# A change to a kernel

A Trainium2 kernel in raw Bass. Each change is traced through the code before it is run; then its result is given, and at the end why.

## The inputs

From the reference program:

~~~python
D_MODEL = 1024
BATCH = 1
SEQ = 256
DEPTH = 1
CONV_A_WIDTH = 512
CONV_A_K = 3
DN_HEADS = 8
DN_DK = 128
DN_DV = 128
DN_CONV_K = 5
CHUNK = 64
DN_QK = DN_HEADS * DN_DK
DN_VW = DN_HEADS * DN_DV
N_BRANCH = 2
D_FF = 2816
N_MOD = 9
EPS = 1e-6
SPLIT_SIZES = (
    CONV_A_WIDTH,
    CONV_A_WIDTH,
    CONV_A_WIDTH,
    2 * DN_QK + DN_VW,
    DN_VW,
    4 * DN_HEADS,
    N_BRANCH * D_MODEL,
)
IN_COLS = sum(SPLIT_SIZES)
SPLIT_OFFSETS = tuple(int(v) for v in np.cumsum(SPLIT_SIZES)[:-1])
DEPTH_2 = 2
N_META = 16
RMS_EPS = 1e-6
D_FF_2 = 4 * D_MODEL
N_EVEN = (DEPTH_2 + 1) // 2
N_ODD = DEPTH_2 // 2
RWKV_HEAD = 64
RWKV_WIDTH = D_MODEL // 2
RWKV_HEADS = RWKV_WIDTH // RWKV_HEAD
DECAY_RANK = 64
ICLR_RANK = 64
GATE_RANK = 128
GN_EPS = RWKV_HEAD * 1e-5
POOL_WIDTH = D_MODEL - RWKV_WIDTH
POOL_WINDOWS = (2, 4, 8, 16)
POOL_GROUPS = len(POOL_WINDOWS)
POOL_GROUP_W = POOL_WIDTH // POOL_GROUPS
EVEN_IN = SHIFT_WIDTH + POOL_WIDTH
DIFF_HEADS = 8
SUBLN_EPS = 1e-5
def setup_inputs(seed=0):
    out = dict(first_inputs(seed))
    for name, value in second_inputs(seed + 1).items():
        if name != "x":
            out[name + "_2"] = value
    return out
def setup_inputs(seed=0):
    import zlib
    import numpy as np
    out = dict(_drawn_inputs(seed))
    spreads = {}
    factors = {'norm_ffn1': 4.367,
     'dn_norm': 35.334,
     'norm_ffn2': 29.41,
     'ev_w_up_2': 2.985,
     'ev_a0_2': 3.246,
     'ev_k_k_2': 102.653,
     'ev_ln_b_2': 3.651,
     'norm_mix': 3.01}
    for name, (base, spread) in spreads.items():
        noise = np.random.default_rng([zlib.crc32(name.encode()), seed]).standard_normal(out[name].shape)
        drawn = base * np.exp(spread * noise) if base else spread * noise
        out[name] = __import__('jax').numpy.asarray(drawn.astype(out[name].dtype))
    for name, factor in factors.items():
        out[name] = (out[name] * factor).astype(out[name].dtype)
    return out
~~~

## The kernel

This version passes the check below. Parts that the changes do not touch are left out, as marked.

~~~python
from contextlib import ExitStack
import numpy as np
import concourse.bass as bass
from concourse import mybir
F32 = mybir.dt.float32
F32R = mybir.dt.float32r
ALU = mybir.AluOpType
ACT = mybir.ActivationFunctionType
AX = mybir.AxisListType
P = 128
D = 1024
DT = D // P
T1 = 256
META = 16
T2 = T1 + META
# ... lines 16 to 19 left out
HEADS = 8
SLAB_K = 8
SLAB_N = 256
RING = 4
LANDED = 16
# ... lines 25 to 48 left out
class Section:
    def __init__(self, name, pairs, kts, pick, rs=1, taker="dve", ada0=None, flat=False):
        self.name, self.pairs, self.kts, self.pick, self.rs = name, pairs, kts, pick, rs
        self.g = len(kts)
        self.ada0, self.flat = ada0, flat
        self.taker, self.r0, self.s0, self.o0, self.t0, self.other = taker, 0, 0, 0, 0, None
class Plan:
    def __init__(self):
        self.sections = []
        self.raw = []
        self.s = self.o = 0
        self.taken = {"act": 0, "dve": 0}
    def add(self, sec, between=()):
        sec.r0, sec.s0, sec.o0 = len(self.raw), self.s, self.o
        sec.t0 = self.taken[sec.taker]
# ... lines 64 to 80 left out
def by_cols(name, kts, layer=0, c0=0):
# ... lines 82 to 103 left out
    return pick
EV_ORDER = (6, 2, 3, 0, 1, 4, 5)
# ... lines 106 to 112 stand in the diff
ADA_IN_MIX = (UPFRONT + BESIDE_UP) // 2
ADA_LATE = UPFRONT + BESIDE_UP + BESIDE_CA
# ... lines 115 to 117 left out
def make_plan():
# ... lines 119 to 123 left out
    S = {}
    def add(name, pairs, pick, kts=K8, between=(), **kw):
        S[name] = plan.add(Section(name, pairs, kts, pick, **kw), between)
# ... lines 127 to 140 left out
    late = ADA_SLABS - ADA_LATE
# ... lines 142 to 159 left out
    for r, (sec, n, g) in enumerate(plan.raw):
# ... lines 161 to 180 left out
def rope():
# ... lines 182 to 184 left out
def constants():
# ... lines 186 to 198 left out
    place, cols, at0 = {}, [], 0
# ... lines 200 to 214 left out
def build(nc, t, plan, S, const_cols, place):
    with ExitStack() as ctx:
        def sb(name, shape, dt=F32, c=ctx):
            return c.enter_context(nc.sbuf_tensor(name, shape, dt))
# ... lines 219 to 236 left out
        raw = sb("raw", [P, RING, SLAB_K, SLAB_N])
        w_at = nc.sbuf_base
        w_hi = sb("w_hi", [P, 2, SLAB_K, SLAB_N], F32R)
        w_lo = sb("w_lo", [P, 2, SLAB_K, SLAB_N], F32R)
# ... lines 241 to 243 left out
        x_hi = sb("x_hi", [P, DT, T2], F32R)
        x_lo = sb("x_lo", [P, DT, T2], F32R)
# ... lines 246 to 256 left out
        stat = sb("stat", [P, 4, T2])
        root_junk = sb("root_junk", [P, 1])
        c_act = sb("c_act", [P, DT])
        banks = [ctx.enter_context(nc.psum_tensor(f"bank{i}", [P, 512], F32)) for i in range(8)]
        def const(name, rows=P):
            a, b = place[name]
            return cst[0:rows, a:b]
# ... lines 264 to 274 left out
        raw_used = sem("raw_used")
        hi_done = sem("hi_done")
        slab_done = sem("slab_done")
        act_took = sem("act_took")
        dve_took = sem("dve_took")
# ... lines 280 to 284 left out
        def link(eng, who, ins):
            steps[who] += 1
            ins.then_inc(step[who], 1)
            eng.wait_ge(step[who], steps[who])
# ... lines 289 to 358 left out
        def act_pairs(act, sec, take, peeled=1, ahead=False, whole=True):
# ... lines 360 to 371 left out
        def dve_pairs(dve, sec, take, between=None, ahead=False, whole=True):
# ... lines 373 to 386 left out
        def keep_busy(stationary, moving, times, bank=7):
            for _ in range(times):
                nc.tensor.matmul(banks[bank][:, 0:moving.shape[-1]], stationary, moving, start=True, stop=True)
        def pe_pairs(pe, sec, xh, xl, L, after=None, norm=None, tile_ready=None, U=2, busy=0, begun=(), by_tiles=False, busy_bank=7, lead=None):
# ... lines 391 to 433 left out
        KA = SLAB // ADA_N
        def dve_ada(dve, blk, b, half, r, r_at, landed, k0=0, k1=KA, odd=stat_odd):
# ... lines 436 to 469 left out
        norm_count, mid_count, lo_count, hi_count, add_count = [0], [0], [0], [0], [0]
        n_add = sem("n_add")
        n_sq, n_sum, n_ms, n_y, n_mid, n_hi, n_lo = (sem(x) for x in ("n_sq", "n_sum", "n_ms", "n_y", "n_mid", "n_hi", "n_lo"))
        def root_tables(act):
            nc.scalar.activation(root_junk[:], col("eps_row", 0), ACT.Abs_reciprocal_sqrt)
        def inverse_root(dve, act_wait, act_done, ms, y, tmp, out, ms_wait=None, between=None):
# ... lines 476 to 483 left out
        class Norm:
            def __init__(self, src, L, a_cols, b_cols=None, prep=None, dst=None, add_to=None, folded=False):
# ... lines 486 to 494 left out
            def square(self, act, u, sq):
                nc.scalar.activation(sq[:, 2 * u:2 * u + 2], self.src[:, 2 * u:2 * u + 2], ACT.Square).then_inc(n_sq, 1)
# ... lines 497 to 502 left out
                        nc.tensor.matmul(banks[6][:, 0:self.L], const("ones"), sq[:, k], start=k == 0, stop=False)
                pe.wait_ge(n_sq, 4 * self.q + u + 1)
                for k in (2 * u, 2 * u + 1):
                    mm = nc.tensor.matmul(banks[6][:, 0:self.L], const("ones"), sq[:, k], start=k == 0, stop=k == DT - 1)
# ... lines 507 to 516 left out
            def root_on_act(self, act, L=None):
                self.rooted_on_act, L = True, L or self.L
                sums = banks[6][:, 0:L]
                act.wait_ge(n_sum, self.q + 1)
                nc.scalar.activation(stat[:, 1, 0:L], sums, ACT.Abs_reciprocal_sqrt, bias=col("eps_row", 0), scale=1.0 / D).then_inc(n_y, 1)
                nc.scalar.activation(stat[:, 0, 0:L], sums, ACT.Identity, bias=col("eps_row", 0), scale=1.0 / D).then_inc(n_ms, 1)
            def root_on_dve(self, dve):
                self.rooted_on_dve, L = True, self.L
                inverse_root(dve, n_y, self.q + 1, stat[:, 0, 0:L], stat[:, 1, 0:L], stat[:, 2, 0:L], stat[:, 3, 0:L], n_ms)
            def on_act(self, act, mid=None, between=None, between_at=0):
# ... lines 527 to 537 left out
            def on_dve(self, dve, mid=None):
# ... lines 539 to 558 left out
            def wait_tile(self, eng, k):
                eng.wait_ge(n_lo, self.lo0 + k + 1)
            def wait_scaled(self, eng, k):
                eng.wait_ge(n_mid, self.mid0 + k + 1)
        class LateNorm(Norm):
            def __init__(self, src, L, a_cols):
                Norm.__init__(self, src, L, a_cols)
                self.add0 = add_count[0]
                add_count[0] += 3
            def on_act(self, act, mid=None, between=None):
                for k in range(DT):
                    nc.scalar.activation(x_of(self.L)[0][:, k, 0:self.L], self.src[:, k], ACT.Identity, bias=0.0, scale=self.a_cols(k)).then_inc(n_hi, 1)
            def on_dve(self, dve, mid=None):
                for k in range(DT):
                    dve.wait_ge(n_hi, self.hi0 + k + 1)
                    nc.vector.scalar_tensor_tensor(out=x_of(self.L)[1][:, k, 0:self.L], in0=self.src[:, k], scalar=self.a_cols(k),
                                                   in1=x_of(self.L)[0][:, k, 0:self.L].bitcast(F32), op0=ALU.mult, op1=ALU.subtract).then_inc(n_lo, 1)
# ... lines 576 to 578 left out
            def add_squares(self, dve, sq, n):
                half = (4, 2, 1)[n]
                if n:
                    dve.wait_ge(n_add, self.add0 + n)
                else:
                    dve.wait_ge(n_sq, 4 * self.q + 4)
                nc.vector.tensor_tensor(sq[:, 0:half], sq[:, 0:half], sq[:, half:2 * half], ALU.add).then_inc(n_add, 1)
            def one_total(self, pe, sq):
                pe.wait_ge(n_add, self.add0 + 3)
                nc.tensor.matmul(banks[6][:, 0:self.L], const("ones"), sq[:, 0], start=True, stop=True).then_inc(n_sum, 1)
            def squared_on_dve(self, dve, rr):
# ... lines 590 to 595 stand in the diff
                    out=scale_col[:], in0=mod[:, 8 * scale:8 * scale + 8], scalar=1.0, in1=col(w_name, 0, 8), op0=ALU.add, op1=ALU.mult))
            return (lambda k: scale_col[:, k:k + 1]), (lambda k: mod[:, 8 * shift + k:8 * shift + k + 1]), prep
        h1 = h[:, :, META:T2]
        norm_ffn1 = Norm(h1, T1, *modulation("norm_ffn1", 0, 1))
# ... lines 600 to 617 left out
        def opening_dve(dve):
            dve.wait_ge(vec_in, 16)
            dve.wait_ge(c_ready, 1)
            def slab(a):
                blk, half = a // 2, a % 2
                dve_ada(dve, blk, blk % 2, half, a, a, LANDED * (a // RING + 1), odd=odd0[0][:])
# ... lines 624 to 650 left out
        class Chain:
            def __init__(self, tag):
                self.p_zero, self.p_ready, self.p_done, self.yu_ready, self.y_half, self.y_mid, self.y_done, self.whole_zero, self.whole_diag, self.whole_done = (
                    sem(f"{x}_{tag}") for x in ("p_zero", "p_ready", "p_done", "yu_ready", "y_half", "y_mid", "y_done", "whole_zero", "whole_diag", "whole_done"))
                self.grown = {"p": 0, "y": 0, "yu": 0, "mid": 0, "diag": 0, "whole": 0, "zero": 0, "clear": 0, "half": 0}
        class Inverse:
            def __init__(self, a_t, x, y, prod, whole, nh, C, flip, on, p_banks=(0, 1), y_banks=(4, 5)):
# ... lines 658 to 810 left out
            def __init__(self, parts, store):
                self.pairs = [(sec, n) for sec, pairs in parts for n in pairs]
                self.store = store
                self.done = {"pe": 0, "act": 0, "dve": 0}
                self.t0 = self.pairs[0][0].t0
            def slab(self, p):
                sec, n = self.pairs[p]
                return sec, 0, numbers(sec, None, 0, n, 0)
# ... lines 819 to 865 left out
            def on_dve(self, dve, upto):
                for m in range(self.done["dve"], upto):
                    if m % 4 == 3 and m // 4 + 2 < len(self.pairs):
                        split_lo(dve, self.slab(m // 4 + 2))
                self.done["dve"] = upto
        def swiglu(ups, down, gate, norm, then, first=False):
# ... lines 872 to 888 left out
                    def _(sp):
                        if first:
                            opening_sp(sp)
                        load_to(sp, down.r0 + 12 + RING)
# ... lines 893 to 908 left out
                        def square(i, u, U):
                            taken(act, down, None, u, 0)
                            then.square(act, u, sq)
# ... lines 912 to 1021 left out
        half_done, half_took, spilled = sem("half_done"), sem("half_took"), sem("spilled")
# ... lines 1023 to 1037 left out
            def _(sp):
                sp.dma_start(w_ba[:], t["w_ba"]).then_inc(small, 16)
                sp.dma_start(heads_row[:], t["heads"]).then_inc(small, 16)
                load_to(sp, S["qkv"].r0 + 12 + RING)
# ... lines 1042 to 1232 left out
                nc.tensor.matmul(banks[6][:, 256:288], const("ones")[0:1], heads_row[:].rearrange("p a b c -> p (a b c)"),
                                 start=True, stop=True).then_inc(ba_sem, 1)
# ... lines 1235 to 1248 left out
                                mm = nc.tensor.matmul(banks[6][:, 32 + 16 * d + 8 * c:40 + 16 * d + 8 * c], const("ones"), g_log[:, c, d], start=True, stop=True)
# ... lines 1250 to 1256 left out
                                mm = nc.tensor.matmul(banks[7][:, at0:at0 + 1], k_sq[:, m % 2, j, c * P:(c + 1) * P], const("ones")[:, 0:1], start=True, stop=True)
# ... lines 1258 to 1293 left out
            def _(sp):
                load_to(sp, S["gates1"].r0 + 1 + RING)
# ... lines 1296 to 1420 left out
            def _(pool):
                pool.wait_ge(a_done, 4)
                inverse[0].clear(pool)
                inverse[0].on_pool(pool)
                pool.wait_ge(a_done, 8)
                inverse[1].clear(pool)
                inverse[1].on_pool(pool)
# ... lines 1428 to 1603 left out
            def _(sp):
                sp.wait_ge(spilled, 16 * 8)
                sp.dma_start(four(zt[:]), stored_tiles(0)).then_inc(z_in, 16)
                sp.dma_start(four(gate[:, 0:DT]), stored_tiles(4)).then_inc(gate_in, 16)
                load_to(sp, S["w_out"].r0 + 4 + RING)
            @block.scalar
            def _(act):
                def square(n):
                    if n >= 2:
                        act.wait_ge(on_sum, n - 1)
                    nc.scalar.activation(osq[:, 2 * (n % 2):2 * (n % 2) + 2], o_sum[:, 2 * n:2 * n + 2], ACT.Square)
                    nc.scalar.activation(qsq[:, 2 * (n % 2):2 * (n % 2) + 2], q_t[:, 2 * n:2 * n + 2], ACT.Square, scale=0.128).then_inc(on_sq, 1)
# ... lines 1616 to 1664 left out
                    nc.tensor.matmul(out, const("ones"), osq[:, 2 * (n % 2):2 * (n % 2) + 2], start=True, stop=False)
                    nc.tensor.matmul(out, const("ones"), qsq[:, 2 * (n % 2):2 * (n % 2) + 2], start=False, stop=True).then_inc(on_sum, 1)
# ... lines 1667 to 1739 left out
        def g_row(layer, k):
            return lambda ft: col("norm_g_2", (layer * 4 + k) * DT + ft)
        class BothNorms(Norm):
            def __init__(self, sq_both, sq_meta, n_sq2):
                Norm.__init__(self, h, T2, None, folded=True)
                add_count[0] += 2
                self.sq_both, self.sq_meta, self.n_sq2 = sq_both, sq_meta, n_sq2
# ... lines 1747 to 1757 left out
                        nc.tensor.matmul(banks[5][:, 0:META], const("ones"), self.sq_meta[:, k], start=k == 0, stop=k == DT - 1)
# ... lines 1759 to 1762 left out
                    nc.tensor.matmul(banks[6][:, 0:T1], const("ones"), sq[:, k], start=k == 0, stop=False)
                for k in (0, 1):
                    nc.tensor.matmul(banks[5][:, META:T2], const("ones"), self.sq_both[:, k], start=k == 0, stop=False)
                pe.wait_ge(n_sq, 4 * self.q + 4)
                for k in (6, 7):
                    mm = nc.tensor.matmul(banks[6][:, 0:T1], const("ones"), sq[:, k], start=False, stop=k == DT - 1)
# ... lines 1769 to 1771 left out
                    nc.tensor.matmul(banks[5][:, META:T2], const("ones"), self.sq_both[:, k], start=False, stop=k == DT - 1)
# ... lines 1773 to 1781 left out
            def on_act(self, act, mid, between):
                self.root_on_act(act, T1)
                between()
                act.wait_ge(q["ms2"], 1)
                nc.scalar.activation(stat[:, 1], stat[:, 0], ACT.Abs_reciprocal_sqrt, bias=col("eps_row", 0)).then_inc(q["y2"], 1)
                Norm.on_act(self, act, mid)
# ... lines 1788 to 1840 left out
        with nc.Block() as block:
            @block.sync
            def _(sp):
                sp.dma_start(w_up[:], t["ev_ups"][:, 0]).then_inc(q["ev_small"], 16)
                sp.dma_start(g_up[:], t["ev_ups"][:, 1]).then_inc(q["ev_small"], 16)
                load_to(sp, S["ev_u"].r0 + 2 + RING)
# ... lines 1847 to 1960 left out
            def _(pe):
# ... lines 1962 to 1979 left out
                def beside_u(i, n, U):
                    if n == 0:
                        pe.wait_ge(q["kk_ms"], 1)
                        pe.wait_ge(q["sh_done"], VAL2 + 1)
                        for c in range(3):
                            C = min(P, T2 - c * P)
# ... lines 1986 to 2037 left out
        with nc.Block() as block:
            @block.sync
            def _(sp):
                sp.dma_start(pool_wc[:], t["pool_w"]).then_inc(m["pw"], 16)
# ... lines 2042 to 2218 left out
            def _(act):
                def square(c):
                    C = min(P, T2 - c * P)
                    act.wait_ge(m["d2"], c + 1)
                    if c:
                        act.wait_ge(m["ms"], c)
                    nc.scalar.activation(dev2[0:C], dev[0:C, c], ACT.Square).then_inc(m["d2_sq"], 1)
                def root(c):
                    C = min(P, T2 - c * P)
# ... lines 2228 to 2233 left out
                def outputs(c):
                    C = min(P, T2 - c * P)
# ... lines 2236 to 2272 left out
            def _(dve):
# ... lines 2274 to 2331 left out
                def solved(c):
                    C = min(P, T2 - c * P)
                    dve.wait_ge(m["ww"], c + 1)
                    nc.vector.tensor_copy(w_r[0:C], banks[1][0:C]).then_inc(m["ww_out"], 1)
                def right_side(c):
                    C = min(P, T2 - c * P)
                    dve.wait_ge(m["rr"], c + 1)
                    nc.vector.tensor_copy(rhs_r[0:C], banks[0][0:C]).then_inc(m["rr_out"], 1)
                def centred(c):
                    C = min(P, T2 - c * P)
# ... lines 2342 to 2346 left out
                def variance(c):
                    C = min(P, T2 - c * P)
# ... lines 2349 to 2351 left out
                def normed(c):
                    C = min(P, T2 - c * P)
# ... lines 2354 to 2441 left out
        def plain(sec, xh, xl, dst, before=None, norm=None, then=None, L=T2, store=None, begun=()):
            late_then = isinstance(then, LateNorm)
            with ExitStack() as c, nc.Block() as block:
                uid[0] += 1
                tile = lambda name, n=L: sb(f"{name}{uid[0]}", [P, DT, n], c=c)
                mid = tile("mid", before.L if before else L) if before or norm else None
                sq = tile("sq") if norm else None
                @block.sync
                def _(sp):
                    load_to(sp, sec.r0 + sec.pairs * sec.g + RING)
                    if store:
                        store(sp, norm)
# ... lines 2454 to 2477 left out
                def _(dve):
                    if before:
                        before.on_dve(dve, mid)
                    dve_pairs(dve, sec, lambda i, u, U: norm.fold(dve, u, sq) if norm else None)
                    if norm:
                        norm.on_dve(dve, mid)
                @block.tensor
                def _(pe):
# ... lines 2486 to 2490 left out
                    if then and not late_then:
                        for u in range(4):
                            then.total(pe, u, sq)
        def mixer_out(sec, layer, tag, hs, L, xh=x_hi, xl=x_lo, begun=()):
            with ExitStack() as c:
                out = sb(f"mixed{tag}", [P, DT, L], c=c)
                norm, then = Norm(out, L, g_row(layer, 1), add_to=hs, folded=True), LateNorm(hs, L, g_row(layer, 2))
# ... lines 2498 to 2509 stand in the diff
                hid_lo = sb(f"mh_lo{layer}", [P, FF2T, pitch], F32R, c)[:, :, 0:L]
                relu = sb(f"relu{layer}", [P, 2, 2, L], c=c)
                sq = sb(f"relu2{layer}", [P, 2, 2, L], c=c)
                mid = over_x[:, 1, :, 0:L]
                s_sq, s_hi, s_lo = (sem(f"{x}{layer}") for x in ("mlp_sq", "mlp_hi", "mlp_lo"))
                with nc.Block() as block:
                    @block.sync
                    def _(sp):
                        load_to(sp, down.r0 + down.pairs * down.g + RING)
                        if store:
                            store(sp, norm)
                    @block.scalar
                    def _(act):
# ... lines 2523 to 2537 left out
                        act_pairs(act, up, take, ahead=True, whole=False)
                        split_hi_ahead(act, down)
                        take(None, up.pairs - 1, 1)
                        def square(i, u, U):
                            taken(act, down, None, u, 0)
# ... lines 2543 to 2549 stand in the diff
                    @block.vector
                    def _(dve):
                        dve.sem_inc(s_lo, 2)
                        before.on_dve(dve)
                        def low_part(i, u, U):
                            b, n = u % 2, at(i, U, u)
                            dve.wait_ge(s_hi, n + 1)
                            nc.vector.tensor_tensor(hid_lo[:, bass.ds(n * 2, 2)], sq[:, b], hid_hi[:, bass.ds(n * 2, 2)].bitcast(F32), ALU.subtract).then_inc(s_lo, 1)
                            if i is None and u == 14:
                                before.squared_on_dve(dve, rr[:])
                        def add_squares(i, u, U):
                            if i is None and u == 13:
                                before.add_squares(dve, squares, 0)
                            if i is None and u == 14:
                                before.add_squares(dve, squares, 1)
                                before.add_squares(dve, squares, 2)
# ... lines 2566 to 2568 left out
                        def scaled(i, u, U):
                            norm.fold(dve, u, squares)
                            outputs_ready(dve, down, None, u, 0)
                            for j in range(2):
# ... lines 2573 to 2579 stand in the diff
                            if i is None and u == 14:
                                before.one_total(pe, squares)
# ... lines 2582 to 2601 stand in the diff
        v_at = sb("v_at", [P, 3, HEADS, P], c=at_)
        by_sin = sb("by_sin", [P, 2, 2, T2], c=at_)
        turning = sb("turning", [P, P + 2 * T2], c=at_)
        rotate, cos_t, sin_t = turning[:, 0:P], turning[:, P:P + T2], turning[:, P + T2:P + 2 * T2]
        prob = sb("prob", [P, 2, 2, T2], c=at_)
# ... lines 2607 to 2612 stand in the diff
        lam_row = sb("lam_row", [1, 4, 64], c=at_)
# ... lines 2614 to 2620 stand in the diff
        names = ("sq", "sum", "ms", "y", "mid", "hi", "lo")
        b_ = {n: sem("b_" + n) for n in names}
        GROUPS, UNITS, STREAMED = 4, 2 * HEADS, 12
        units = [(head, qt) for head in range(HEADS) for qt in range(2)]
        woven = [S[f"od_{x}{g}"] for g in range(GROUPS) for x in "qkv"] + [S["od_out"]]
        slots = range(-4, UNITS + 6)
# ... lines 2627 to 2632 stand in the diff
        def score_banks(n):
            return (4, 5) if n > STREAMED and n % 2 else (2, 3)
# ... lines 2635 to 2638 left out
        def slab(p):
            return woven[p], 0, numbers(woven[p], None, 0, 0, 0)
        def target(g, kind, j):
            return q_at[:, 2 * g + j] if kind == 0 else k_at[:, 2 * g + j]
        def kept(kind):
# ... lines 2644 to 2649 left out
        with nc.Block() as block:
            @block.sync
            def _(sp):
                sp.dma_start(turning[:], t["turning"]).then_inc(a["turn"], 16)
                sp.dma_start(lam_row[:], t["od_lambda_2"]).then_inc(a["lam"], 16)
                load_to(sp, S["od_out"].r0 + 1 + RING)
            @block.tensor
            def _(pe):
                def quarter(m):
                    p, j, k0 = m // 4, m // 2 % 2, 4 * (m % 2)
                    sec, _, (r, r_at, s, s_at, _) = slab(p)
                    cols = kept(p % 3)
                    if m % 4 == 0:
                        pe.wait_ge(raw_used, r + 1 + RING)
                        if p == 0:
                            keep_busy(w_hi[:, s_at % 2, 0, 0:P], w_hi[:, s_at % 2, 1], FIRST_BUSY)
                    if k0 == 0 and p:
                        if j:
                            taken(pe, woven[p - 1], None, 0, 0)
                        else:
                            pe.wait_ge(a["half_took"], p)
# ... lines 2671 to 2677 stand in the diff
                        nc.tensor.matmul(out, hi, x_lo[:, k, cols], start=False, stop=False)
# ... lines 2679 to 2684 stand in the diff
                    if kind:
                        pe.wait_ge(a["rope"], 4 * g + 2)
                    elif g:
                        pe.wait_ge(a["v_out"], 2 * g)
                    n = T2 - kept(kind).start
                    for j in range(2):
                        pe.wait_ge(a["by_sin"], 4 * g + 2 * kind + j + 1)
                        nc.tensor.matmul(banks[4 + j][:, 0:n], rotate, by_sin[:, kind, j, 0:n], start=True, stop=True).then_inc(a["rot"], 1)
                def rows_of_values(g):
                    half_took = 3 * g + 3
# ... lines 2695 to 2706 left out
                def scores(n):
                    head, qt, C, K = dims(n)
# ... lines 2709 to 2718 left out
                def transposed_weights(n):
                    head, qt, C, K = dims(n)
# ... lines 2721 to 2727 left out
                def weighted_values(n):
                    head, qt, C, K = dims(n)
# ... lines 2730 to 2748 left out
                    nc.tensor.matmul(sum_bank(g)[:].rearrange("p (j n) -> p j n", j=2), const("ones"), asq[:], start=True, stop=True).then_inc(b_["sum"], 1)
# ... lines 2750 to 2762 left out
                for s in slots:
# ... lines 2764 to 2767 left out
                        scores(s)
                    if s in SUMMED:
# ... lines 2770 to 2775 stand in the diff
                        transposed_weights(s - 2)
# ... lines 2777 to 2787 left out
                        begin_out()
# ... lines 2789 to 2794 stand in the diff
                def turn_products(g, kind, j):
                    p = 3 * g + kind
                    half_ready(dve, p, j)
                    if g == 0 and kind == 0 and j == 0:
# ... lines 2799 to 2808 stand in the diff
                    for j in range(2):
                        dve.wait_ge(a["rot"], 4 * g + 2 * kind + j + 1)
                        if j:
                            taken(dve, woven[p], None, 0, 0)
                        else:
                            dve.wait_ge(a["half_took"], p + 1)
                        y = target(g, kind, j)
                        nc.vector.tensor_tensor(y, y, banks[4 + j][:, 0:n], ALU.add).then_inc(a["rope"], 1)
                def unit(n):
                    now, before = 0 <= n < UNITS, 0 <= n - 1 < UNITS
                    if now:
                        head, qt, C, K = dims(n)
                        b = n % 2
                        two = [banks[x] for x in score_banks(n)]
# ... lines 2823 to 2827 left out
                    if before:
                        _, _, C1, K1 = dims(n - 1)
                        b1 = (n - 1) % 2
                        m_ = smx[0:C1, b1]
                    if now:
                        dve.wait_ge(step["dve"], masked)
                        for comp in range(2):
# ... lines 2835 to 2841 stand in the diff
                        dve.wait_ge(step["dve"], inverse)
                        weight = mark("dve", nc.vector.tensor_tensor(m_[:, 8:9], m_[:, 7:8], lam[0:C1], ALU.mult))
                        if n >= 3:
                            dve.wait_ge(u_["tr"], n - 2)
                        first = mark("dve", nc.vector.tensor_scalar(attn[0:C1, b1, 0:K1], prob[0:C1, b1, 0, 0:K1], m_[:, 6:7], None, ALU.mult))
                    if before:
                        dve.wait_ge(step["dve"], max(first, weight))
                        nc.vector.scalar_tensor_tensor(out=attn[0:C1, b1, 0:K1], in0=prob[0:C1, b1, 1, 0:K1], scalar=m_[:, 8:9], in1=attn[0:C1, b1, 0:K1],
                                                       op0=ALU.mult, op1=ALU.add).then_inc(u_["attn"], 1)
# ... lines 2851 to 2853 left out
                def normed(g):
                    inverse_root(dve, b_["y"], g + 1, art[:, g % 2], art[:, 2 + g % 2], art[:, 4], art[:, 5])
                    nc.vector.scalar_tensor_tensor(out=both(o_at, g), in0=both(o_at, g), scalar=sub_w[:], in1=art[:, 5], op0=ALU.mult, op1=ALU.mult).then_inc(b_["mid"], 1)
# ... lines 2857 to 2874 stand in the diff
                        if i == 2:
# ... lines 2876 to 2880 left out
                        mean_square(SUMMED[s])
# ... lines 2882 to 2894 stand in the diff
                    for group in ROOTED.get(s - 2, ()):
                        low(group)
            @block.scalar
            def _(act):
# ... lines 2899 to 2901 left out
                def copy_values(g, j):
                    half_ready(act, 3 * g + 2, j)
                    if g:
                        act.wait_ge(a["vr"], 2 * g)
                    nc.scalar.activation(v_t2[:, j], banks[j][:, 0:T2], ACT.Copy).then_inc(act_took if j else a["half_took"], 1)
# ... lines 2907 to 2915 stand in the diff
                    act.wait_ge(u_["nmax"], n + 1)
                    if n >= 2:
# ... lines 2918 to 2924 stand in the diff
                    act.wait_ge(u_["tr"], n + 1)
                    if n >= 2:
                        act.wait_ge(u_["pv"], n - 1)
                    for kt in range(qt + 2):
                        R = min(P, K - kt * P)
                        ins = nc.scalar.activation(attn_tr[0:R, n % 2, kt, 0:C], banks[6][0:R, kt * P:kt * P + C], ACT.Copy)
                    ins.then_inc(u_["tr_out"], 1)
                def head_out(head):
# ... lines 2933 to 2936 left out
                    act.wait_ge(u_["o_out"], head + 1)
                    nc.scalar.activation(asq[:, head % 2], o_at[:, head], ACT.Square).then_inc(b_["sq"], 1)
                def root(g):
                    act.wait_ge(b_["ms"], g + 1)
                    nc.scalar.activation(art[:, 2 + g % 2], art[:, g % 2], ACT.Abs_reciprocal_sqrt).then_inc(b_["y"], 1)
# ... lines 2942 to 2950 stand in the diff
                        value_rows(s // 4)
# ... lines 2952 to 2955 left out
                    if 0 <= s - 2 < UNITS:
# ... lines 2957 to 2962 stand in the diff
                        root(group)
# ... lines 2964 to 2967 left out
                        split_next(3 * g + 2)
# ... lines 2969 to 2974 stand in the diff
                norm.wait_tile(sp, k)
                sp.dma_start(t["out"][:, k], h1[:, k]).then_inc(stored, 16)
            sp.wait_ge(stored, 16 * DT)
        mlp(S["mlp1_1"], S["mlp2_1"], 1, before_mlp, lambda: None, h1, T1, store)
# ... lines 2979 to 2987 left out
    plan, S = make_plan()
# ... lines 2989 to 3011 left out
~~~

## The check

Each version is built for the chip and then run in the instruction-level simulator with its race detector on. The run must end, and the outputs must be finite and agree with the reference within bounds. A version can fail by a data race, a semaphore race, a deadlock, NaN or inf, wrong values, a read of memory that it has not written, or a refusal by the build. The simulator fills memory that was never written with NaN and refuses most reads of bytes that still belong to an earlier tile.

## Change 1, to the kernel above

~~~diff
--- before.py
+++ after.py
@@ -106,7 +106,7 @@
 NEEDED = P
 GAP_BUSY, LATE_BUSY, FIRST_BUSY, TAIL_BUSY = 40, 32, 20, 8
 LEVEL_BUSY, STEP_BUSY, END_BUSY = 12, 8, 24
-UP_BUSY, RECURRENT_BUSY = 28, 50
+UP_BUSY, RECURRENT_BUSY, SEAM_BUSY = 28, 50, 12
 X_BEFORE = 112
 OPEN_BUSY = (2, 5, 9, 7, 3)
 ADA_SLABS, UPFRONT, BESIDE_UP, BESIDE_CA = 36, 8, FF1T, 2
@@ -590,6 +590,10 @@
                 L = self.L
                 inverse_root(dve, n_y, self.q + 1, stat[:, 0, 0:L], stat[:, 1, 0:L], stat[:, 2, 0:L], stat[:, 3, 0:L], n_ms)
                 link(dve, "dve", nc.vector.tensor_tensor(rr, stat[:, 3, 0:L], stat[:, 3, 0:L], ALU.mult))
+        class AttentionNorm(LateNorm):
+            def __init__(self, src, L, a_cols):
+                LateNorm.__init__(self, src, L, a_cols)
+                lo_count[0] -= DT
         def modulation(w_name, shift, scale):
             def prep(dve):
                 link(dve, "dve", nc.vector.scalar_tensor_tensor(
@@ -2498,12 +2502,13 @@
                 plain(sec, xh, xl, out, norm=norm, then=then, L=L, begun=begun)
             return then
         def mlp(up, down, layer, before, make_then, hs, L, store=None):
-            whole = ExitStack()
-            out = sb(f"down_out{layer}", [P, DT, L], c=whole)
+            kept, whole = ExitStack(), ExitStack()
+            out = sb(f"down_out{layer}", [P, DT, L], c=kept)
             squares = sb(f"late_sq{layer}", [P, DT, L], c=whole)
             rr = sb(f"late_rr{layer}", [P, L], c=whole)
             norm = Norm(out, L, g_row(layer, 3), add_to=hs, folded=True)
             then = make_then()
+            late = isinstance(then, AttentionNorm)
             with ExitStack() as c:
                 pitch = -(-L // 64) * 64
                 hid_hi = sb(f"mh_hi{layer}", [P, FF2T, pitch], F32R, c)[:, :, 0:L]
@@ -2543,7 +2548,7 @@
                             norm.square(act, u, squares)
                         act_pairs(act, down, square, ahead=True)
                         norm.on_act(act)
-                        if then:
+                        if then and not late:
                             for u in range(4):
                                 norm.wait_tile(act, 2 * u + 1)
                                 then.square(act, u, squares)
@@ -2573,7 +2578,10 @@
                                 ins = nc.vector.tensor_tensor(out[:, 2 * u + j], out_bank(down, u, j)[:, 0:L], rr[:], ALU.mult)
                             ins.then_inc(dve_took, 1)
                         dve_pairs(dve, down, scaled, ahead=True)
-                        norm.on_dve(dve, mid)
+                        if late:
+                            norm.root_on_dve(dve)
+                        else:
+                            norm.on_dve(dve, mid)
                     @block.tensor
                     def _(pe):
                         def one_total(i, u, U):
@@ -2582,20 +2590,24 @@
                         pe_pairs(pe, up, *x_of(L), L, one_total, norm=before)
                         pe_pairs(pe, down, hid_hi, hid_lo, L, tile_ready=lambda k: pe.wait_ge(s_lo, 2 + k // 2 + 1))
                         norm.total(pe, 3, squares)
-                        if then:
+                        if late:
+                            keep_busy(hid_hi[:, 0, 0:P], hid_hi[:, 1, 0:T1], SEAM_BUSY)
+                        elif then:
                             keep_busy(hid_hi[:, 0, 0:P], hid_hi[:, 1, 0:T1], GAP_BUSY)
                             for u in range(4):
                                 then.total(pe, u, squares)
             whole.close()
+            if late:
+                return then, norm, out, kept
+            kept.close()
             return then
         before_mlp = mixer_out(S["ev_out"], 0, "0", h, T2, begun=POOL_TILES)
-        before_attention = mlp(S["mlp1_0"], S["mlp2_0"], 0, before_mlp, lambda: Norm(h, T2, g_row(1, 0)), h, T2)
+        before_attention, mlp_norm, mlp_out, mlp_kept = mlp(S["mlp1_0"], S["mlp2_0"], 0, before_mlp, lambda: AttentionNorm(h, T2, g_row(1, 0)), h, T2)
         end_of_stage()
         LAM_INIT = float(0.8 - 0.6 * np.exp(-0.3))
         od = ExitStack()
         o_hi, o_lo = (sb(n, [P, HEADS, T1], F32R, od) for n in ("o_hi", "o_lo"))
         at_ = ExitStack()
-        mid_od = sb("mid_od", [P, DT, T2], c=at_)
         q_at, o_at = (sb(n, [P, HEADS, T1], c=at_) for n in ("q_at", "o_at"))
         k_at = sb("k_at", [P, HEADS, T2], c=at_)
         v_t2 = sb("v_t2", [P, 2, T2], c=at_)
@@ -2607,6 +2619,8 @@
         attn = sb("attn", [P, 2, T2], c=at_)
         attn_tr = sb("attn_tr", [P, 2, 3, P], c=at_)
         smx = sb("smx", [P, 2, 10], c=at_)
+        cos_k, sin_k = (sb(n, [P, T2], c=at_) for n in ("cos_k", "sin_k"))
+        root_q, root_k = (sb(n, [P, 4], c=at_) for n in ("root_q", "root_k"))
         asq = sb("asq", [P, 2, T1], c=at_)
         art = sb("art", [P, 6, 2, T1], c=at_)
         sub_w = sb("sub_w", [P, 1], c=at_)
@@ -2614,7 +2628,7 @@
         lam_p = sb("lam_p", [1, 2, 64], c=at_)
         lam_s = sb("lam_s", [1, 4], c=at_)
         lam = sb("lam", [P, 1], c=at_)
-        names = ("turn", "lam", "lam_x", "lam_e", "lam_mm", "half_done", "half_took", "by_sin", "rot", "rope", "vr", "v_out")
+        names = ("turn", "lam", "lam_x", "lam_e", "lam_mm", "half_done", "half_took", "by_sin", "rot", "rope", "vr", "v_out", "x_low", "root", "root_mm", "root_col", "turn_k")
         a = {n: sem("a_" + n) for n in names}
         names = ("sc", "mask", "max", "nmax", "exp", "p0", "attn", "tr", "tr_out", "pv", "o_out")
         u_ = {n: sem("u_" + n) for n in names}
@@ -2627,6 +2641,7 @@
         SUMMED = {8: 0, 12: 1, 16: 2, 19: 3}
         ROOTED = {8: (0,), 16: (1, 2), 19: (3,)}
         OUT_BEGUN = 6
+        ROOT_COLUMNS = [(META, P), (META + P, P), (0, P), (P, P), (2 * P, META)]
         def dims(n):
             head, qt = units[n]
             return head, qt, P, META + (qt + 1) * P
@@ -2671,7 +2686,7 @@
                     out = banks[j][:, 0:T2 - cols.start]
                     for k in range(k0, k0 + 4):
                         if p == 0 and j == 0:
-                            before_attention.wait_tile(pe, k)
+                            pe.wait_ge(a["x_low"], k + 1)
                         hi = w_hi[:, s_at % 2, k, j * P:(j + 1) * P]
                         lo = w_lo[:, s_at % 2, k, j * P:(j + 1) * P]
                         nc.tensor.matmul(out, hi, x_hi[:, k, cols], start=k == 0, stop=False)
@@ -2679,6 +2694,11 @@
                         mm = nc.tensor.matmul(out, lo, x_hi[:, k, cols], start=False, stop=k == 7)
                     if k0:
                         mm.then_inc(slab_done if j else a["half_done"], 1)
+                def root_columns():
+                    pe.wait_ge(a["root"], 1)
+                    for n, (t0, size) in enumerate(ROOT_COLUMNS):
+                        mm = nc.tensor.matmul(banks[7][0:size, 300 + n:301 + n], stat[0:1, 3, t0:t0 + size], const("ones")[0:1, 0:1], start=True, stop=True)
+                    mm.then_inc(a["root_mm"], 1)
                 def rotated(g, kind):
                     if g == 0 and kind == 0:
                         pe.wait_ge(a["turn"], 16)
@@ -2770,6 +2790,10 @@
                         group_sum(SUMMED[s])
                     if STREAMED < s < UNITS + 2:
                         keep_busy(w_hi[:, woven[11].s0 % 2, 0, 0:P], w_hi[:, woven[11].s0 % 2, 1], TAIL_BUSY, 1)
+                    if s == -3:
+                        before_attention.one_total(pe, mlp_out)
+                    if s == -1:
+                        root_columns()
                     if s < STREAMED:
                         quarter(first + 1)
                     if 0 <= s - 2 < UNITS:
@@ -2789,6 +2813,11 @@
                     if s == -1:
                         pe.wait_ge(a["lam_x"], 2)
                         nc.tensor.matmul(banks[6][:, 0:1], const("ones")[0:1], lam_s[0:1, 3:4], start=True, stop=True).then_inc(a["lam_mm"], 1)
+            @block.gpsimd
+            def _(pool):
+                sec, g, (r, r_at, s, s_at, landed) = slab(1)
+                pool.wait_ge(hi_done, s + 1)
+                nc.gpsimd.tensor_tensor(w_lo[:, s_at % 2], raw[:, r_at % RING], w_hi[:, s_at % 2].bitcast(F32), ALU.subtract).then_inc(raw_used, 1)
             @block.vector
             def _(dve):
                 scale = 64 ** -0.5
@@ -2799,10 +2828,13 @@
                         dve.wait_ge(a["turn"], 16)
                     if g:
                         dve.wait_ge(a["rot"], 4 * (g - 1) + 2 * kind + j + 1)
+                    if g == 0 and kind == 1 and j == 0:
+                        dve.wait_ge(a["turn_k"], 2)
                     cols = kept(kind)
                     n = T2 - cols.start
-                    nc.vector.tensor_tensor(by_sin[:, kind, j, 0:n], banks[j][:, 0:n], sin_t[:, cols], ALU.mult).then_inc(a["by_sin"], 1)
-                    nc.vector.tensor_tensor(target(g, kind, j), banks[j][:, 0:n], cos_t[:, cols], ALU.mult).then_inc(dve_took if j else a["half_took"], 1)
+                    cos_x, sin_x = (cos_k, sin_k) if kind else (cos_t, sin_t)
+                    nc.vector.tensor_tensor(by_sin[:, kind, j, 0:n], banks[j][:, 0:n], sin_x[:, cols], ALU.mult).then_inc(a["by_sin"], 1)
+                    nc.vector.tensor_tensor(target(g, kind, j), banks[j][:, 0:n], cos_x[:, cols], ALU.mult).then_inc(dve_took if j else a["half_took"], 1)
                 def turned(g, kind):
                     n = T2 - kept(kind).start
                     p = 3 * g + kind
@@ -2835,7 +2867,7 @@
                             ins = nc.vector.reduce_max(smx[0:C, b, comp:comp + 1], two[comp][0:C, 0:K], AX.X)
                         top = mark("dve", ins)
                         dve.wait_ge(step["dve"], top)
-                        nc.vector.tensor_scalar(smx[0:C, b, 2:4], smx[0:C, b, 0:2], -scale, None, ALU.mult).then_inc(u_["nmax"], 1)
+                        nc.vector.tensor_scalar(smx[0:C, b, 2:4], smx[0:C, b, 0:2], root_q[0:C, 2 + qt:3 + qt], None, ALU.mult).then_inc(u_["nmax"], 1)
                     if before:
                         dve.wait_ge(u_["exp"], n)
                         inverse = mark("dve", nc.vector.reciprocal(m_[:, 6:8], m_[:, 4:6]))
@@ -2857,18 +2889,45 @@
                 def low(g):
                     dve.wait_ge(b_["hi"], g + 1)
                     nc.vector.tensor_tensor(both(o_lo, g), both(o_at, g), both(o_hi, g).bitcast(F32), ALU.subtract).then_inc(b_["lo"], 1)
-                before_attention.on_dve(dve, mid_od)
-                split_lo(dve, slab(1))
+                def residual_and_low():
+                    for n in range(DT + 4):
+                        if n < DT:
+                            nc.vector.scalar_tensor_tensor(out=mlp_out[:, n], in0=mlp_out[:, n], scalar=mlp_norm.a_cols(n), in1=stat[:, 3],
+                                                           op0=ALU.mult, op1=ALU.mult).then_inc(n_mid, 1)
+                        k = n - 2
+                        if 0 <= k < DT:
+                            dve.wait_ge(n_mid, mlp_norm.mid0 + k + 1)
+                            nc.vector.tensor_tensor(h[:, k], h[:, k], mlp_out[:, k], ALU.add).then_inc(n_lo, 1)
+                        k = n - 4
+                        if k >= 0:
+                            dve.wait_ge(n_hi, before_attention.hi0 + k + 1)
+                            nc.vector.scalar_tensor_tensor(out=x_lo[:, k], in0=h[:, k], scalar=before_attention.a_cols(k), in1=x_hi[:, k].bitcast(F32),
+                                                           op0=ALU.mult, op1=ALU.subtract).then_inc(a["x_low"], 1)
+                def root_of_keys():
+                    inverse_root(dve, n_y, before_attention.q + 1, stat[:, 0], stat[:, 1], stat[:, 2], stat[:, 3], n_ms)
+                    dve.sem_inc(a["root"], 1)
+                    nc.vector.tensor_tensor(sin_k[:], sin_t, stat[:, 3], ALU.mult).then_inc(a["turn_k"], 1)
+                    nc.vector.tensor_tensor(cos_k[:], cos_t, stat[:, 3], ALU.mult).then_inc(a["turn_k"], 1)
+                def root_columns_out():
+                    dve.wait_ge(a["root_mm"], 1)
+                    nc.vector.tensor_scalar(root_q[:, 0:2], banks[7][:, 300:302], scale, None, ALU.mult)
+                    nc.vector.tensor_scalar(root_q[:, 2:4], banks[7][:, 300:302], -scale, None, ALU.mult)
+                    nc.vector.tensor_copy(root_k[:, 0:2], banks[7][:, 302:304])
+                    nc.vector.tensor_copy(root_k[0:META, 2:3], banks[7][0:META, 304:305]).then_inc(a["root_col"], 1)
+                residual_and_low()
+                before_attention.add_squares(dve, mlp_out, 0)
                 dve.wait_ge(a["lam"], 16)
                 link(dve, "dve", nc.vector.tensor_tensor(lam_p[:], lam_row[:, 0:4:2], lam_row[:, 1:4:2], ALU.mult))
                 nc.vector.reduce_sum(lam_s[:, 0:2], lam_p[:], AX.X).then_inc(a["lam_x"], 1)
                 link(dve, "dve", nc.vector.tensor_scalar(sub_w[:], col("od_subln_w_2", 0), 1.0 - LAM_INIT, None, ALU.mult))
-                dve.wait_ge(a["lam_e"], 1)
-                link(dve, "dve", nc.vector.tensor_tensor(lam_s[:, 2:3], lam_s[:, 1:2], lam_s[:, 0:1], ALU.subtract))
-                nc.vector.tensor_scalar(lam_s[:, 3:4], lam_s[:, 2:3], -LAM_INIT, None, ALU.add).then_inc(a["lam_x"], 1)
+                def lam_of_exponentials():
+                    dve.wait_ge(a["lam_e"], 1)
+                    link(dve, "dve", nc.vector.tensor_tensor(lam_s[:, 2:3], lam_s[:, 1:2], lam_s[:, 0:1], ALU.subtract))
+                    nc.vector.tensor_scalar(lam_s[:, 3:4], lam_s[:, 2:3], -LAM_INIT, None, ALU.add).then_inc(a["lam_x"], 1)
                 for s in slots:
                     i, g = s % 4, s // 4 + 1
                     if s == 0:
+                        root_columns_out()
                         dve.wait_ge(a["lam_mm"], 1)
                         link(dve, "dve", nc.vector.tensor_copy(lam[:], banks[6][:, 0:1]))
                     if s < STREAMED:
@@ -2882,13 +2941,22 @@
                     if s < STREAMED:
                         if i == 0:
                             turn_products(g, 0, 0)
+                        if s == -4:
+                            before_attention.add_squares(dve, mlp_out, 1)
+                            before_attention.add_squares(dve, mlp_out, 2)
                         if i == 1:
                             turn_products(g, 0, 1)
+                        if s == -3:
+                            root_of_keys()
+                        if s == -2:
+                            lam_of_exponentials()
                         if i == 2:
                             turn_products(g, 1, 1)
                         if i == 3:
                             turned(g, 1)
                         if i and 3 * g + i + 1 < len(woven):
+                            if s == -3:
+                                dve.wait_ge(raw_used, slab(1)[2][0] + 1 + RING)
                             split_lo(dve, slab(3 * g + i + 1))
                     for group in ROOTED.get(s - 1, ()):
                         normed(group)
@@ -2907,9 +2975,12 @@
                 def value_rows(g):
                     two = lambda x: x.rearrange("p (a n) -> p a n", n=P)
                     act.wait_ge(a["vr"], 2 * g + 1)
-                    nc.scalar.activation(v_at[:, 0:2, 2 * g:2 * g + 2], banks[4][:].rearrange("p (c j n) -> p c j n", c=2, j=2), ACT.Copy).then_inc(a["v_out"], 1)
+                    act.wait_ge(a["root_col"], 1)
+                    for c in range(2):
+                        ins = nc.scalar.activation(v_at[:, c, 2 * g:2 * g + 2], two(banks[4][:, 2 * c * P:2 * (c + 1) * P]), ACT.Copy, scale=root_k[:, c:c + 1])
+                    ins.then_inc(a["v_out"], 1)
                     act.wait_ge(a["vr"], 2 * g + 2)
-                    nc.scalar.activation(v_at[0:META, 2, 2 * g:2 * g + 2], two(banks[5][0:META, 0:2 * P]), ACT.Copy).then_inc(a["v_out"], 1)
+                    nc.scalar.activation(v_at[0:META, 2, 2 * g:2 * g + 2], two(banks[5][0:META, 0:2 * P]), ACT.Copy, scale=root_k[0:META, 2:3]).then_inc(a["v_out"], 1)
                 def exponentials(n):
                     head, qt, C, K = dims(n)
                     b = n % 2
@@ -2918,7 +2989,7 @@
                         act.wait_ge(u_["attn"], n - 1)
                     for comp in range(2):
                         ins = nc.scalar.activation(prob[0:C, b, comp, 0:K], banks[score_banks(n)[comp]][0:C, 0:K], ACT.Exp, bias=smx[0:C, b, 2 + comp:3 + comp],
-                                                   scale=64 ** -0.5, accum_out=smx[0:C, b, 4 + comp:5 + comp])
+                                                   scale=root_q[0:C, qt:qt + 1], accum_out=smx[0:C, b, 4 + comp:5 + comp])
                     ins.then_inc(u_["exp"], 1)
                 def tr_copy(n):
                     head, qt, C, K = dims(n)
@@ -2942,9 +3013,13 @@
                 def high(g):
                     act.wait_ge(b_["mid"], g + 1)
                     nc.scalar.activation(both(o_hi, g), both(o_at, g), ACT.Copy).then_inc(b_["hi"], 1)
-                before_attention.on_act(act, mid_od, lambda: split_hi(act, slab(1)))
-                act.wait_ge(a["lam_x"], 1)
-                nc.scalar.activation(lam_s[:, 0:2], lam_s[:, 0:2], ACT.Exp).then_inc(a["lam_e"], 1)
+                for k in range(DT):
+                    act.wait_ge(n_lo, mlp_norm.lo0 + k + 1)
+                    nc.scalar.activation(x_hi[:, k], h[:, k], ACT.Identity, bias=0.0, scale=before_attention.a_cols(k)).then_inc(n_hi, 1)
+                    if k == 1:
+                        split_hi(act, slab(1))
+                    if k % 2:
+                        before_attention.square(act, k // 2, mlp_out)
                 for s in slots:
                     i, g = s % 4, s // 4 + 1
                     if i == 1 and 1 <= s <= STREAMED + 1:
@@ -2957,6 +3032,11 @@
                         tr_copy(s - 2)
                     if s < STREAMED and i in (1, 2):
                         split_next(3 * g + i - 1)
+                    if s == -3:
+                        before_attention.root_on_act(act)
+                    if s == -2:
+                        act.wait_ge(a["lam_x"], 1)
+                        nc.scalar.activation(lam_s[:, 0:2], lam_s[:, 0:2], ACT.Exp).then_inc(a["lam_e"], 1)
                     if s >= 4 and s % 2 == 0 and (s - 4) // 2 < HEADS:
                         head_out((s - 4) // 2)
                     for group in ROOTED.get(s, ()):
@@ -2969,6 +3049,7 @@
         at_.close()
         before_mlp = mixer_out(S["od_out"], 1, "1", h1, T1, o_hi, o_lo, range(OUT_BEGUN))
         od.close()
+        mlp_kept.close()
         stored = sem("stored")
         def store(sp, norm):
             for k in range(DT):
~~~

### Trace

1. Hunks in order.
- SEAM_BUSY = 12 is added.
- AttentionNorm(LateNorm) takes DT back from lo_count.
- mlp splits its stack into kept (out) and whole. In the late case layer 0 computes only its root, and returns norm, out and kept.
- mid_od goes. cos_k, sin_k, root_q, root_k and semaphores x_low, root, root_mm, root_col, turn_k come.
- PE: waits on x_low, one_total into bank 6 at s=-3, root_columns into bank 7 columns 300–304 at s=-1.
- Pool: w_lo of slab(1), incrementing raw_used.
- DVE: key tables, root_q in unit, residual_and_low, key root, column copies, later lambda.
- ACT: value_rows and exponentials take pointer scales. x_hi and squares stand before the loop, root at s=-3, Exp of lambda at s=-2.
- mlp_kept closes after od.

2. Algebra. Is dropping the norm before the projections legal? q, k and v are each linear in the token's x, so the token's root can be applied afterwards. Keys: sin_k and cos_k carry stat[:,3] along the token axis, and rotation mixes only partitions. Queries: `scale=root_q[0:C, qt:qt+1]` and bias `-scale*root*max`; the root is positive, so the max commutes. Values: root_k per key row. ROOT_COLUMNS gives queries starting at 16 and 144, keys at 0, 128 and 256 (16 rows). dims gives K=144 or 272 in blocks of 128, which agrees. Columns 300:302 go to root_q, 302:304 and 304 to root_k. The masking lines are left out, so how large its constant is against a small root cannot be seen.

3. Hand-over of mlp_norm. root_on_dve waits for n_y and n_ms and writes stat[:,3,0:272]. The visible squared_on_dve reads stat[:,3] straight after inverse_root, and root_of_keys relies on the same ending; inverse_root's body is left out. The block ends before residual_and_low reads stat[:,3].

4. residual_and_low by hand. n=0,1: scale tiles 0,1, n_mid to mid0+2. n=2: scale tile 2, wait mid0+1, add tile 0, n_lo to lo0+1. n=4: scale tile 4, add tile 2, wait hi0+1, low part of tile 0. ACT produces hi0+1 after lo0+1, already issued at n=2. n=11: add range over, low part of tile 7 waits hi0+8; ACT needs lo0+8, given at n=9. Does the DVE read of h[:,k] lack a wait on its own add? The n_hi wait carries it, since ACT waited for that n_lo. No cycle.

5. mlp_out reuse. ACT's square(u) overwrites tiles 2u, 2u+1 when k=2u+1, after n_lo lo0+2u+2, so both DVE reads have completed. add_squares 0 waits n_sq 4q+4; halves 1 and 2 wait add0+1 and add0+2; one_total waits add0+3. LateNorm reserves exactly 3.

6. Counts for later norms. n_sq 4, n_sum 1, n_y 1, n_ms 1, n_hi 8 and n_add 3 are all supplied. n_lo receives none from AttentionNorm, and `lo_count[0] -= DT` matches. n_mid: also none. LateNorm's visible methods raise none either, yet lines 486–494 and 576–578 are left out, so how mid_count treats it is unseen. The visible pattern fits with no reservation.

7. Pool's slab(1). It waits `hi_done, s + 1`, then reads raw and w_hi and writes w_lo. Both operands are SBUF and no PSUM is touched, so their places are legal for GPSIMD. The w_lo slot's last PE reader is in the mlp block, finished. Can raw_used be met by either engine? Slab 0's increment belongs to the previous block, since the old code began this block with slab 1. DVE's next one, slab 2 at s=-3, is preceded by `dve.wait_ge(raw_used, slab(1)[2][0] + 1 + RING)`, the very value PE expects for slab 1. The increments are totally ordered. The tuple has five names, as in quarter. split_hi(slab(1)) sits at k==1 and needs nothing from DVE beyond lo0+2.

8. Deadlock over slots -4 to 0, assuming three quarters per slot (first is left out). s=-4: DVE turn_products(0,0,0) needs quarter 1, which needs x_low up to 8, issued before; then adds 1 and 2. s=-3: PE one_total follows those adds; ACT root waits n_sum; DVE root_of_keys waits n_y and n_ms. ACT's split_next(0) wants slab 0 freed, which quarter 3 does in the same slot. Quarter 4 wants Pool only. s=-2: ACT Exp waits lam_x 1, given before the loop; DVE waits lam_e, which follows split_next(1), freed by quarter 7. Quarter 6 needs DVE's s=-3 product. s=-1: root_columns waits root from s=-3; the lambda matmul waits lam_x 2 from s=-2. s=0: DVE waits root_mm. ACT value_rows(0) comes at s=1, after root_col. No cycle. The call turn_products(g,1,0) is left out; its wait on turn_k 2 is safe from s=-2 on. Since quarter 5 would be the last quarter of s=-3, that is where it fits.

9. root_of_keys ordering. Does `dve.sem_inc(a["root"], 1)` fire before stat[:,3] has landed? A sequencer increment is no completion signal by the Trainium skill's PSUM page. It depends on inverse_root ending in a link; squared_on_dve and normed both consume its result at once, and the VectorE page warns such reads would be stale without a wait. That supports the ending wait.

10. Bank 6. one_total writes 272 columns; ACT reads twice. The lambda matmul overwrites column 0 after lam_x 2, which DVE raises after root_of_keys waited for n_y and n_ms, so both ACT reads are finished. Closed.

11. Bank 7. Five start=True matmuls with K=1, N=1, out at partition 0; nothing accumulates, so clearing bits does no harm. DVE reads wait root_mm. keep_busy for p==0 precedes on PE. Later users in printed lines require attention weights made by DVE after s=0; the bank of weighted_values is left out. Rows 0:16 of column 304 alone are read, and alone are written.

12. root_q inside DVE: it is written, then used as a pointer scalar in unit(0). The linked tensor_copy of lam stands between and is waited for. ACT sees root_q through u_nmax. root_k: the increment sits on the last of four in-order DVE ops. Pointer scale on ACT.Copy: the ScalarE page allows per-partition scale operands. Shapes in the loop of value_rows are [128,2,128] on both sides.

13. turn_k: two increments, waited as 2 before the first key product. Later groups follow on the same engine. sin_t was waited for in turn_products(0,0,0).

14. Space. mid_od (8704 bytes) is exchanged for the kept out (8704), plus 2176+32. mlp layer 0 already holds 8704+8704+1088+2·40960+8704, about 109,000 bytes. Attention has kept 8704, od 16384 and about 74,000, near 99,000, below it. Closing order is kept under od under at_, so LIFO holds. Layer 1 has then None, so late is False and kept closes.

15. Weighing. No fault was found. The riskiest new access is Pool's increment of raw_used beside DVE's; DVE's wait at s=-3 closes it. Remaining doubt lies in the unseen mid_count, the mask constant and the unseen users of bank 7. A pass is forecast.

Verdict before the run: it passes the check (chance of passing: 77 in 100).

### Result

The version passed the check. It also gave the right result on a Trainium2 chip.

## Why change 1 passed

A near version failed with a data race:

~~~text
PsumBankConflict: PSUM bank conflict (core 0): DVE READ(bank6) and the earlier PE WRITE(bank6) both use PSUM bank 6, partitions 0-31, and nothing orders them: the earlier instruction is PE instruction #9881 and engine DVE is only synchronized with PE instructions through #9880.
Prior Instruction I-14035 :  PE Matmult wait:S[a_lam_x]>=2 out=[dt.float32@bank6_set:[[512, 128], [1, 1]]] in=[dt.float32@lam_s_set+3:[[4, 1], [1, 1]], dt.float32@cst_set:[[1472, 1], [1, 128]]] start_tensor_calc=True stop_tensor_calc=True tile_size=(32, 128) tile_position=(0, 0)  update:S[a_lam_mm]++1
[cut]
~~~

From that version to this one:

~~~diff
--- before.py
+++ after.py
@@ -2698,5 +2698,5 @@
                     pe.wait_ge(a["root"], 1)
                     for n, (t0, size) in enumerate(ROOT_COLUMNS):
-                        mm = nc.tensor.matmul(banks[6][0:size, 300 + n:301 + n], stat[0:1, 3, t0:t0 + size], const("ones")[0:1, 0:1], start=True, stop=True)
+                        mm = nc.tensor.matmul(banks[7][0:size, 300 + n:301 + n], stat[0:1, 3, t0:t0 + size], const("ones")[0:1, 0:1], start=True, stop=True)
                     mm.then_inc(a["root_mm"], 1)
                 def rotated(g, kind):
@@ -2911,8 +2911,8 @@
                 def root_columns_out():
                     dve.wait_ge(a["root_mm"], 1)
-                    nc.vector.tensor_scalar(root_q[:, 0:2], banks[6][:, 300:302], scale, None, ALU.mult)
-                    nc.vector.tensor_scalar(root_q[:, 2:4], banks[6][:, 300:302], -scale, None, ALU.mult)
-                    nc.vector.tensor_copy(root_k[:, 0:2], banks[6][:, 302:304])
-                    nc.vector.tensor_copy(root_k[0:META, 2:3], banks[6][0:META, 304:305]).then_inc(a["root_col"], 1)
+                    nc.vector.tensor_scalar(root_q[:, 0:2], banks[7][:, 300:302], scale, None, ALU.mult)
+                    nc.vector.tensor_scalar(root_q[:, 2:4], banks[7][:, 300:302], -scale, None, ALU.mult)
+                    nc.vector.tensor_copy(root_k[:, 0:2], banks[7][:, 302:304])
+                    nc.vector.tensor_copy(root_k[0:META, 2:3], banks[7][0:META, 304:305]).then_inc(a["root_col"], 1)
                 residual_and_low()
                 before_attention.add_squares(dve, mlp_out, 0)
~~~

The easiest place to break was the PSUM home of the five root columns. At `s == -1` PE issues `root_columns()`. Later in the same slot it issues the lambda matmul into `banks[6][:, 0:1]`, held only by `pe.wait_ge(a["lam_x"], 2)`, which DVE raised at `s == -2`.

At `s == 0` DVE runs `root_columns_out()` behind `dve.wait_ge(a["root_mm"], 1)`. Its wait on `a["lam_mm"]` comes only afterwards. So the lambda matmul may be writing while DVE reads the columns.

The near version kept those columns in `banks[6]`, columns 300 to 304. Disjoint columns do not help, because the Trainium skill's PSUM page makes bank and quadrant the unit of conflict. The message says the same: a PE write with `wait:S[a_lam_x]>=2` and `update:S[a_lam_mm]++1`, with DVE synchronized only through the instruction before it. The DVE reader is cut off. It is likely one of the four reads in `root_columns_out`, since the lambda copy waits for `lam_mm`.

The passing version writes and reads `banks[7]` for these columns, so `root_mm` orders all that DVE needs there.

The trace in hindsight. Step 11 decided it by placing the columns in bank 7 and tying the reads to `root_mm`. It never set DVE's column reads against the lambda matmul. Step 10 examined that matmul only against ACT's reads, and step 15 ranked Pool's `raw_used` increment as the riskiest access.

Step 8 is false in "Quarter 4 wants Pool only": quarter 4 has p=1, j=0, k0=0, so it also meets `pe.wait_ge(a["half_took"], p)` with value 1. `turn_products(0, 0, 0)` supplies that at s=-4, so no cycle follows.

Steps 2, 3, 6, 8, 9 and 11 rested partly on left-out lines: the mask constant, `inverse_root`, `mid_count`, `first` and the bank 7 users. The simulator pass and the right result on the chip settle these for this version.

To carry over. When a change parks a small matmul result in a PSUM bank that another matmul also uses, check that the reader's wait covers every PE write to that bank issued before the read may run, not only the write that produced the data. Disjoint columns do not separate them.
